# A change to a kernel

A Trainium2 kernel in raw Bass. Each change is traced through the code before it is run; then its result is given, and at the end why.

## The inputs

From the reference program:

~~~python
D_MODEL = 1024
BATCH = 1
SEQ = 512
DEPTH = 2
N_MIXERS = 2
N_A_LAYERS = (DEPTH + 1) // 2
N_B_LAYERS = DEPTH // 2
HG_EXPAND = 128
HG_HEADS = D_MODEL // HG_EXPAND
HG_KDIM = HG_EXPAND
HG_VDIM = D_MODEL // HG_HEADS
HG_CHUNK = 32
ATT_HEAD_DIM = 128
ATT_HEADS = D_MODEL // ATT_HEAD_DIM
DILATED_GROUPS = ((128, 1), (512, 4), (2048, 16))
N_GROUPS = len(DILATED_GROUPS)
ATT_QKV_COLS = N_GROUPS * 3 * ATT_HEADS * ATT_HEAD_DIM
ROPE_THETA = 500000.0
ROPE_DIM = ATT_HEAD_DIM // 4
D_FF = -(-(8 * D_MODEL) // (3 * 256)) * 256
NORM_EPS = 1e-6
ATT_HEADS_2 = 8
ATT_KV_HEADS = 2
ATT_HEAD_DIM_2 = 64
ATT_GROUP = ATT_HEADS_2 // ATT_KV_HEADS
WINDOW = 128
ATT_BLOCK = 128
ROPE_DIM_2 = ATT_HEAD_DIM_2 // 4
M_HEADS = 4
M_QK_DIM = 64
M_V_DIM = 128
M_CHUNK = 64
D_FF_2 = 4 * D_MODEL
EPS = 1e-6
ATT_Q_W = ATT_HEADS_2 * ATT_HEAD_DIM_2
ATT_KV_W = ATT_KV_HEADS * ATT_HEAD_DIM_2
M_QK_W = M_HEADS * M_QK_DIM
M_V_W = M_HEADS * M_V_DIM
D_IN = sum(IN_WIDTHS)
def setup_inputs(seed=0):
    out = dict(first_inputs(seed))
    for name, value in second_inputs(seed + 1).items():
        if name != "x":
            out[name + "_2"] = value
    return out
def setup_inputs(seed=0):
    import zlib
    import numpy as np
    out = dict(_drawn_inputs(seed))
    spreads = {}
    factors = {'norm_mix_2': 6.487,
     'att_q_norm_2': 8.0,
     'att_k_norm_2': 8.0,
     'att_sinks_2': 34.363,
     'm_head_norm_2': 8.0,
     'norm_ffn_2': 3.713}
    for name, (base, spread) in spreads.items():
        noise = np.random.default_rng([zlib.crc32(name.encode()), seed]).standard_normal(out[name].shape)
        drawn = base * np.exp(spread * noise) if base else spread * noise
        out[name] = jnp.asarray(drawn.astype(out[name].dtype))
    for name, factor in factors.items():
        out[name] = (out[name] * factor).astype(out[name].dtype)
    return out
~~~

## The kernel

This version passes the check below. Parts that the changes do not touch are left out, as marked.

~~~python
import concourse.bass as bass
import numpy as np
from concourse import mybir
from contextlib import ExitStack
F32 = mybir.dt.float32
F32R = mybir.dt.float32r
BF16 = mybir.dt.bfloat16
U16 = mybir.dt.uint16
I32 = mybir.dt.int32
ACT = mybir.ActivationFunctionType
ALU = mybir.AluOpType
AX = mybir.AxisListType.X
P = 128
# ... lines 14 to 16 left out
TB = S // P
# ... lines 18 to 26 left out
M_HEADS, M_CHUNK, M_DK = 4, 64, 64
# ... lines 28 to 33 left out
def constants():
# ... lines 35 to 48 left out
    q8 = np.zeros((P, 2))
    q8[:64, 0] = q8[64:, 1] = M_DK ** -0.5
    f["q8"] = q8
# ... lines 52 to 60 left out
    sel4 = np.zeros((P, M_HEADS, P))
    for h in range(M_HEADS):
# ... lines 63 to 69 left out
    tok = (4 * a_[None, :] + r_[:, None]).reshape(-1)
    qt, qa = tok[:, None], np.tile(a_, 4)[:, None]
# ... lines 72 to 88 left out
    at, where = 0, {}
# ... lines 90 to 93 left out
class Counts:
    def __init__(self, eng):
        self.eng, self.seen, self.given = eng, {}, {}
    def take(self, sem, n=1):
        self.seen[sem] = self.seen.get(sem, 0) + n
        self.eng.wait_ge(sem, self.seen[sem])
# ... lines 100 to 103 left out
    def give(self, ins, sem, n=1):
        ins.then_inc(sem, n)
        self.given[sem] = self.given.get(sem, 0) + n
    def made(self, sem, n):
        self.given[sem] = self.given.get(sem, 0) + n
    def own(self, sem):
        self.eng.wait_ge(sem, self.given[sem])
# ... lines 111 to 146 left out
def build(nc, a, out, where1, where2, where3, stop=None):
# ... lines 148 to 156 left out
    with ctx:
# ... lines 158 to 166 left out
        tmp = sb("tmp", [P, 8, S])
# ... lines 168 to 172 left out
        rstd, gbias = last_columns[:, 0:3 * TB].rearrange("p (a j) -> p a j", a=3), last_columns[0:M_HEADS, 12:16]
# ... lines 174 to 191 left out
        with ExitStack() as room:
            gate = sb("gate", [P, 16, S], F32, room)
            with ExitStack() as sub:
                z_km, z_vm = sb("z_km", [P, TB, 256], F32, sub), sb("z_vm", [P, TB, M_HEADS, P + 1], F32, sub)
                z_om, z_if = sb("z_om", [P, 4, S], F32, sub), sb("z_if", [M_HEADS, 2, S], F32, sub)
                srow = sb("srow", [M_HEADS, 8, 8], F32, sub)
# ... lines 198 to 201 left out
                with ExitStack() as sub2:
                    m_state = sb("m_state", [P, 7, P + 1], F32, sub2)
# ... lines 204 to 214 left out
        row = [cosT[0:M_HEADS, :], masks[0:M_HEADS, 2 * S:4 * S].bitcast(F32), sinT[0:M_HEADS, :],
               masks[0:M_HEADS, 0:2 * S].bitcast(F32)]
        decay_row, sdiag = sinT[64:64 + M_HEADS, :], srow[:, 0:M_HEADS, :]
        MAX_HI, MAX_LO, DECAY_HI, DECAY_LO = (slice(32 * i, 32 * i + M_HEADS) for i in range(4))
        mcol, sinks_neg = mod[:, 0:80], mod[:, 80:96]
        z_qm = yT[:, 6:8, :]
        G = ctx.enter_context(nc.psum_tensor("G", [P, 4, 512], F32))
        X = ctx.enter_context(nc.psum_tensor("X", [P, 4, 512], F32))
# ... lines 223 to 230 left out
        st = {k: sem("start_" + k) for k in ("columns", "columns_copied", "cond", "bounds", "std", "rstd", "x_transposed", "x_normed", "normed_transposed",
# ... lines 232 to 239 left out
        s_part, s_first, s_acc, s_mix = sem("half_tile_summed"), sem("first_square_ready"), sem("first_squares_added"), sem("mix_ready")
        s_h, s_n, s_uhi, s_u = sem("h_tile_ready"), sem("normed_tile_ready"), sem("u_hi_ready"), sem("u_ready")
        s_silu, s_ff, s_fhi, s_fr = sem("silu_ready"), sem("hidden_ready"), sem("hidden_hi_ready"), sem("hidden_split")
        d2p, d2a = sem("dve_made_for_pe"), sem("dve_made_for_act")
        a2d, a2p = sem("act_made_for_dve"), sem("act_made_for_pe")
        p2d, p2a = sem("pe_made_for_dve"), sem("pe_made_for_act")
        hs = {k: sem("hgrn_" + k) for k in ("logs", "sums", "decays", "ready", "scores", "masked", "k_end", "k_end_transposed", "k_end_copied", "updates",
                                            "states", "output", "squares", "std", "normed", "transposed", "scaled", "done")}
        ms = {k: sem("mlstm_" + k) for k in ("softplus", "rows", "rows_exp", "rows_upper", "rows_split", "rows_selected", "columns", "columns_copied", "k_transposed", "k_copied", "exponents", "weights_exp",
                                             "q_alone", "k_end", "scores", "decay", "weights", "q_decayed", "updates", "states",
                                             "output", "squares", "variance", "std", "normed", "transposed", "done")}
        ws = {k: sem("window_" + k) for k in ("q_squares", "k_squares", "q_sums", "k_sums", "q_std", "k_std", "q_scaled", "q_rotated", "k_rotated", "k_ready",
                                              "scores", "maximum", "weights", "normalized", "transposed", "copied", "output", "done", "sinks")}
        s_gate = sem("gates_ready")
        at = {k: sem("attention_" + k) for k in ("rotated", "scores", "maximum", "weights", "transposed", "copied",
                                                 "output", "scaled", "output_transposed", "done")}
        s_rope1, s_back, s_res, s_out = sem("first_rope_done"), sem("result_transposed"), sem("result_ready"), sem("result_written")
        c1 = lambda k: con1[:, where1[k][0]:where1[k][1]]
        ident, ones, halves, freq, sign, q8 = (c1(k) for k in ("ident", "ones", "half", "freq", "sign", "q8"))
        mk = lambda k, lo, hi: masks[:, where3[k][0] + lo:where3[k][0] + hi].bitcast(BF16)
        identb = mk("identb", 0, P)
# ... lines 261 to 265 left out
        out_view = X[:, 2:4, :].rearrange("p b (i c) -> p (b i) c", c=256)
# ... lines 267 to 270 left out
        blk = lambda j: slice(j * P, (j + 1) * P)
        PASSES = ((0, 0), (0, 1), (1, 0))
        SUM_COLS = 96
        sums_of = lambda bank: bank[:, 0:TB * SUM_COLS].rearrange("p (j c) -> p j c", c=SUM_COLS)
        z_run = lambda *parts: [(sum(n for _, n in parts[:i]), first, n) for i, (first, n) in enumerate(parts)]
        Z_COLUMNS = (z_run((Z["q_a"], 512)), z_run((Z["k_a"], P), (Z["o_m"], P), (Z["q_m"], 256)), z_run((Z["k_m"], 512)),
                     z_run((Z["v_m"] + 256, 256), (Z["v_a"], P), (Z["if"], 2 * M_HEADS)), z_run((Z["o_m"] + P, 3 * P)))
# ... lines 278 to 305 left out
        def win_start(u):
            return 26 + 2 * u
        def win_at(T, after):
            return [u for u in range(WIN_UNITS) if win_start(u) + after == T]
        def head_start(h):
            return 62 + 4 * h
        def heads_at(T, after):
# ... lines 313 to 318 stand in the diff
        HG_LOGS, HG_SCANS, HG_EXPS, HG_READY = ((17, 18), (33, 35)), (19, 20, 36, 37), (20, 21, 37, 40), (21, 22, 41, 42)
        HG_ADA = {ADA_FIRST: (2, 4, 10), ADA_FIRST + 1: (7, 9, 14), ADA_FIRST + 2: (12, 13, 18), ADA_FIRST + 3: (16, 17, 21),
                  ADA_FIRST + 4: (28, 33, 38), ADA_FIRST + 5: (44, 45, 47), ADA_FIRST + 6: (49, 53, 55), ADA_FIRST + 7: (57, 61, 63)}
        FIRST_ADA, FIRST_SUMS = (0, 2, 1, 3), (G[:, 3, 0:256], G[:, 3, 256:512], X[:, 3, 0:256], X[:, 2, 0:256])
        ON_PE = {0: 2, 1: 2, 2: 2}
        FIRST_COLS = 64
        first_raw = [t.rearrange("p (s k n) -> p s k n", s=2, k=4) for t in (flat(hg_q[:, :, :]), flat(hg_f[:, :, :]), flat(hg_v[:, :, :]), flat(hg_g[:, :, :]))]
# ... lines 326 to 344 left out
        half = [slice(0, 256), slice(256, 512)]
# ... lines 346 to 426 left out
        def _(sp):
# ... lines 428 to 456 left out
            for name in order:
# ... lines 458 to 463 left out
                if name in ("z0", "z1"):
                    if name == "z0":
                        sp.wait_ge(s_rope1, 1)
                    else:
                        sp.wait_ge(ms["decay"], M_HEADS)
# ... lines 469 to 499 left out
        def _(act):
# ... lines 501 to 533 left out
            def norm_tail(name):
# ... lines 535 to 553 left out
                def deviation(hf, bank):
                    n.take(s_sqd)
                    j = slice(2 * hf, 2 * hf + 2)
                    n.give(sc.activation(rstd[:, 0, j], sums_of(X[:, bank, :])[:, j, 0], ACT.Sqrt, bias=EPS, scale=1.0 / D), s_std)
# ... lines 558 to 560 left out
                def sum_squares(hf, i):
# ... lines 562 to 565 left out
                    k = slice(4 + 2 * i, 6 + 2 * i)
# ... lines 567 to 576 left out
                def new_h_squares(hf, i):
# ... lines 578 to 581 left out
                    k = slice(4 + 2 * i, 6 + 2 * i)
# ... lines 583 to 623 left out
                else:
                    n.own(s_first)
                    sum_squares(0, 0)
                    y_scale(0, slice(0, 512))
                    y_scale(1, slice(0, 512))
                    sum_squares(0, 1)
                    y_scale(2, slice(0, 512))
                    deviation(0, 0)
                    y_scale(3, slice(0, 512))
                    n.own(s_sq0)
# ... lines 634 to 691 left out
            def normed(k):
# ... lines 693 to 783 left out
            def attention(T):
# ... lines 785 to 800 left out
                for t in att_at(T, 6):
                    if t % TB == TB - 1:
                        h = t // TB
                        act.wait_ge(at["output_transposed"], h + 1)
                        sc.copy(yT[:, h, :].rearrange("p (i a r) -> p i a r", i=TB, r=4), X[:, 3, :].rearrange("p (i r a) -> p i a r", i=TB, r=4)).then_inc(at["done"], 1)
                        n.made(at["done"], 1)
            def attention_tick(T):
# ... lines 808 to 825 left out
                for k in ks:
                    act.wait_ge(at["done"], k + 1)
# ... lines 828 to 916 left out
            def z_ticks(l):
                z_freed[0] = plan[f"z{l}"]["mine"] + 20
                for T in range(8, Z_TICKS):
# ... lines 920 to 924 left out
                    if T == BR_TICK - 3:
                        act.wait_ge(s_inner, plan[f"zg{l}"]["inner0"] + plan[f"zg{l}"]["blocks"])
                        act.wait_ge(ws["done"], n.given[ws["done"]])
# ... lines 928 to 1031 left out
        def _(dve):
            n = Counts(dve)
            v = nc.vector
            tt, ts, stt = v.tensor_tensor, v.tensor_scalar, v.scalar_tensor_tensor
            def link(ins):
                n.give(ins, s_dve)
                n.own(s_dve)
# ... lines 1039 to 1117 left out
            def boundary(name):
# ... lines 1119 to 1214 left out
                def normed(hf, k):
# ... lines 1216 to 1241 left out
                else:
# ... lines 1243 to 1267 left out
                    normed(0, 3)
                    lower(0, 2)
                    normed(0, 4)
                    lower(0, 3)
                    for k in range(5, KT):
                        normed(0, k)
# ... lines 1274 to 1284 left out
                if c0 is not None:
                    n.own(s_h)
# ... lines 1287 to 1289 left out
                for k in range(KT):
                    normed(1, k)
# ... lines 1292 to 1295 left out
            def mixing(l, q):
                m0, c0, g0 = 48 * l + 24 * q, 32 * l + 16 * q, 32 * l + 16 * q
                stt(mix[:, c0:c0 + 8], mod[:, m0 + 8:m0 + 16], 1.0, cols_b[:, g0:g0 + 8], ALU.add, ALU.mult)
                return stt(mix[:, c0 + 8:c0 + 16], mod[:, m0 + 16:m0 + 24], 1.0, cols_b[:, g0 + 8:g0 + 16], ALU.add, ALU.mult)
# ... lines 1300 to 1309 left out
            n.take(st["std"])
# ... lines 1311 to 1349 left out
            n.give(ts(lbc[:, 1, :], lbc[:, 0, :], -1.0, 1.0, ALU.mult, ALU.add), st["bounds_ready"])
            n.take(s_in, 16 * 6)
            def hgrn(T):
# ... lines 1353 to 1362 left out
                    n.give(v.tensor_tensor_scan(hg_f[:, h, :], tmp[:, 6, :], hg_f[:, h, :], 0.0, ALU.mult, ALU.add), hs["sums"])
                for h in hg_pair(HG_READY, T):
# ... lines 1365 to 1369 left out
                    n.give(stt(hg_f[:, h, :], yT[:, 4 + h % 4, :], lbc[:, 1, h:h + 1], Di, ALU.mult, ALU.mult), hs["ready"])
# ... lines 1371 to 1373 left out
                for h in hg_at(T, 1):
                    n.take(hs["updates"])
                    link(v.tensor_copy(hg_state[:, 1, :], X[:, 0, 0:P]))
                    for c in range(1, 15):
                        ins = stt(hg_state[:, c + 1, :], hg_state[:, c, :], decay[:, h, c:c + 1], X[:, c % 4, blk(c // 4)], ALU.mult, ALU.add)
                        if c < 14:
                            link(ins)
                    n.give(ins, hs["states"])
                for h in hg_at(T, 4):
                    n.take(hs["std"])
# ... lines 1384 to 1386 left out
                    n.give(tt(by4(tmp[:, 5, :]), by4(X[:, 0, :]), rstd[:, 1, :].unsqueeze(2).broadcast_to([P, TB, P]), ALU.mult), hs["normed"])
                for h in hg_at(T, -1):
                    if h:
                        n.take(hs["k_end_transposed"])
                    n.own(hs["ready"])
# ... lines 1392 to 1396 left out
            def hg_gated(h):
                n.take(hs["scaled"])
                dve.wait_ge(s_free["act"], hg_landed("g", h))
                n.give(tt(hg_g[:, h, :], hg_q[:, h, :], hg_g[:, h, :], ALU.mult), hs["done"])
# ... lines 1401 to 1403 left out
            def hg_ticks():
                for T in range(HG_TICKS):
# ... lines 1406 to 1409 left out
                    elif T == 62:
                        n.own(hs["done"])
# ... lines 1412 to 1421 left out
                n.own(hs["done"])
# ... lines 1423 to 1425 left out
                n.own(hs["done"])
                hg_lower(7)
            def rope_tables():
# ... lines 1429 to 1435 left out
                link(ts(tmp[:, 0, :], tmp[:, 0, :], freq, None, ALU.mult))
                link(ts(tmp[:, 1, :], tmp[:, 0, :], float(1 / two_pi), magic, ALU.mult, ALU.add))
                link(ts(tmp[:, 1, :], tmp[:, 1, :], -magic, None, ALU.add))
                for c in (c_a, c_b, c_c):
                    link(stt(tmp[:, 0, :], tmp[:, 1, :], -c, tmp[:, 0, :], ALU.mult, ALU.add))
                n.give(ts(tmp[:, 2, :], tmp[:, 0, :], 3.1415925, -3.1415925, ALU.min, ALU.max), d2a)
                n.take(a2d)
                link(ts(sinT[:, :], sinT[:, :], sign, None, ALU.mult))
# ... lines 1444 to 1450 left out
            def attention(T):
                for t in att_at(T, 0):
# ... lines 1453 to 1456 left out
                    ts(stat[:, c + 1:c + 2], stat[:, c:c + 1], -ATT_SCALE, None, ALU.mult).then_inc(at["maximum"], 1)
                for t in att_at(T, 4):
                    c = 4 * (t % 2)
                    dve.wait_ge(at["output"], t + 1)
                    link(v.reciprocal(stat[:, c + 3:c + 4], stat[:, c + 2:c + 3]))
                    ts(att_o[t % 2], X[:, t % 2, 0:P], stat[:, c + 3:c + 4], None, ALU.mult).then_inc(at["scaled"], 1)
            def rotation(p, b, j, part):
# ... lines 1464 to 1467 left out
                if part == 0:
                    dve.wait_ge(s_free["act"], plan[f"at_qk{p}"]["mine"] + 4 * b + 2 * j + 2)
                    if n.given.get(at["rotated"]):
                        n.own(at["rotated"])
# ... lines 1472 to 1492 left out
            def window_keys(T, l):
                swap = [i + 8 if i < 8 else i - 8 if i < 16 else i for i in range(32)]
                if T == 8 and l == 0:
                    n.give(ts(sinks_neg, sinks[:, :], -1.0, None, ALU.mult), s_dve)
# ... lines 1497 to 1504 left out
                elif T == 20:
                    n.take(s_con2, 32)
                    n.own(s_dve)
                    link(stt(z_k[:, 0, :], z_k[:, 0, :], cols_b[:, KN + l:KN + l + 1], tmp[:, 4, :], ALU.mult, ALU.mult))
                    n.give(rope(z_k[:, 0:1, :], tmp[:, 4:5, :], swap, P, 1), ws["k_rotated"])
                elif T == 21:
                    for t in range(4):
                        ins = stt(z_q[:, t, :], z_q[:, t, :], cols_b[:, QN + l:QN + l + 1], tmp[:, t, :], ALU.mult, ALU.mult)
                    n.give(ins, ws["q_scaled"])
                elif T in (22, 24):
                    i = T - 22
                    n.own(ws["q_scaled"])
                    if i == 0:
                        n.own(ws["k_rotated"])
                    n.give(rope(z_q[:, i:i + 2, :], tmp[:, 4 + i:6 + i, :], swap, P, 2), ws["q_rotated"])
            def window(T, l):
# ... lines 1521 to 1526 left out
                for u in win_at(T, 0):
# ... lines 1528 to 1530 left out
                    link(stt(stat[:, c + 2:c + 4], stat[:, c:c + 2], -(SW_DIM ** -0.5), sinks_neg[:, h:h + 2], ALU.mult, ALU.min))
                    n.give(tt(stat[:, c + 6:c + 8], stat[:, c + 2:c + 4], sinks[:, h:h + 2], ALU.add), ws["maximum"])
            def m_gates(T):
# ... lines 1534 to 1536 left out
                wide = lambda t: t.unsqueeze(2).broadcast_to([M_HEADS, 8, M_CHUNK])
                g = srow[:, 0, :]
                if T == 42:
                    n.take(ms["softplus"])
                    link(ts(R[1], gf, 0.0, None, ALU.min))
# ... lines 1542 to 1562 left out
                elif T == 48:
                    link(v.tensor_tensor_scan(gf, R[3], R[2], 0.0, ALU.add, ALU.max))
                    ts(R[2], gf, -1.0, None, ALU.mult)
# ... lines 1566 to 1571 left out
                elif T == 54:
                    n.take(ms["rows_upper"])
                    tt(sdiag[:, :, :], srow[:, 6:7, :].broadcast_to([M_HEADS, M_HEADS, 8]),
                       sel4[0:M_HEADS, :].rearrange("p (h c) -> p h c", h=M_HEADS)[:, :, 0:8], ALU.mult)
                    tt(rows_r[MAX_LO, :], R[2], rows_r[MAX_HI, :].bitcast(F32), ALU.subtract)
                    n.give(tt(rows_r[DECAY_LO, :], decay_row, rows_r[DECAY_HI, :].bitcast(F32), ALU.subtract), ms["rows_split"])
                elif T == 60:
                    n.take(ms["columns"])
                    for i in range(3):
                        v.tensor_copy(mcol[:, 16 * i:16 * i + 16].rearrange("p (j h) -> p j h", j=TB),
# ... lines 1582 to 1592 stand in the diff
                    n.own(ms["columns_copied"])
                    q_alone(0)
                for h in heads_at(T, 0):
                    k_end(h)
                for h in heads_at(T, 1):
                    W = tmp[:, (0, 5)[h % 2], :]
                    n.take(ms["weights_exp"])
                    n.take(ms["scores"])
                    n.give(tt(W, W, X[:, 1, :], ALU.mult), ms["weights"])
# ... lines 1602 to 1618 stand in the diff
                for h in heads_at(T, 5):
                    n.take(ms["squares"])
                    den = out_view[:, :, P:P + 1].rearrange("p j o -> p (j o)")
                    link(ts(stat[:, 0:4], den, -1.0, None, ALU.mult))
                    link(tt(stat[:, 4:8], den, stat[:, 0:4], ALU.max))
                    link(tt(stat[:, 4:8], stat[:, 4:8], mcol[:, 32 + h:48:4], ALU.max))
                    link(stt(stat[:, 8:12], stat[:, 4:8], EPS, stat[:, 4:8], ALU.mult, ALU.mult))
                    n.give(stt(stat[:, 12:16], stat[:, 12:16], 1.0 / P, stat[:, 8:12], ALU.mult, ALU.add), ms["variance"])
                    n.take(ms["std"])
                    link(v.reciprocal(stat[:, 20:24], stat[:, 16:20]))
                    n.give(tt(yT[:, 4 + h, :].rearrange("p (j c) -> p j c", j=TB), out_view[:, :, 0:P],
                              stat[:, 20:24].unsqueeze(2).broadcast_to([P, TB, P]), ALU.mult), ms["normed"])
                for h in heads_at(T, 7):
# ... lines 1632 to 1634 left out
                    n.give(stt(yT[:, 4 + h, :], X[:, 3, :], cols_a[:, MHN + 4 * l + h:MHN + 4 * l + h + 1], z_om[:, h, :],
                               ALU.mult, ALU.mult), ms["done"])
# ... lines 1637 to 1658 left out
            def m_split(T):
                for k in M_SPLIT.get(T, ()):
                    n.own(ms["done"])
# ... lines 1662 to 1676 left out
            for name in order:
                if name == "hg":
                    hg_ticks()
                elif name in TAILS:
# ... lines 1681 to 1687 left out
                    n.own(s_mix)
# ... lines 1689 to 1717 left out
                elif name.startswith("z"):
                    v.memset(z_ift[:, :, :], 0.0)
                    n.give(v.memset(z_vm[:, :, :, P:P + 1], 1.0), d2a)
# ... lines 1721 to 1754 left out
        def _(pe):
            n = Counts(pe)
            mm, tr = nc.tensor.matmul, nc.tensor.transpose
# ... lines 1758 to 1778 left out
            def plain(name, b, x_hi, x_lo, tiles, x0, chunks, ms=range(4), tick=None):
                g = plan[name]
                for s in chunks:
# ... lines 1782 to 1785 left out
                    for m in ms:
# ... lines 1787 to 1803 left out
                        if joined and s == 0:
                            for f in range(4):
                                nc.tensor.matmul(G[:, m, blk(f)], hT[:, 4 + f, blk(m)], ident, start=f == 0, stop=False, is_transpose=True, skip_group_check=True)
                        for part in (spec if isinstance(spec, list) else [None]):
                            for k in range(nk):
# ... lines 1809 to 1812 left out
                                for iw, ix in PASSES:
                                    first = kk == 0 and (iw, ix) == (0, 0) and (part is None or part is spec[0]) and not joined
                                    last = kk == last_k and (iw, ix) == (1, 0)
                                    if part is None:
                                        c0, c1_ = spec or (m * P, m * P + P)
                                        ins = mm(G[0:c1_ - c0, m, :], w[iw][:, k, c0:c1_], xs[ix][:, x0(b) + kk, :],
                                                 start=first, stop=last, skip_group_check=True)
                                    else:
                                        tok, (c0, c1_), (o0, o1) = part
                                        ins = mm(G[:, m, o0:o1], tokens(xs[ix][:, kk, :], tok), w[iw][:, k, c0:c1_],
                                                 start=first, stop=last, skip_group_check=True)
# ... lines 1824 to 1827 left out
            def last_k_apart(name, b, x_hi, x_lo, x0, tick):
# ... lines 1829 to 1832 left out
                def step(m, k):
                    if m == 0:
                        pe.wait_ge(split_done, base + x0(b) + k + 1)
                    for iw, ix in PASSES:
                        ins = mm(G[:, m, :], w[iw][:, k, blk(m)], xs[ix][:, x0(b) + k, :], start=(k, iw, ix) == (0, 0, 0), stop=(k, iw, ix) == (3, 1, 0),
                                 skip_group_check=True)
# ... lines 1839 to 1846 left out
            def tokens(t, tok):
                return t[:, blk(tok)] if isinstance(tok, int) else t[:, tok]
            def half_step(name, hf, s, m, k, b, x_hi, x_lo):
                g, slot, kk = plan[name], slot_of(name, b, s), 4 * s + k
                w, xs = (w_hi[slot], w_lo[slot]), (x_hi, x_lo)
                for iw, ix in PASSES:
                    ins = mm(half_tile(hf, m), w[iw][:, k, m * P:m * P + P], xs[ix][:, kk, half[hf]],
                             start=m % 2 == 0 and kk == 0 and (iw, ix) == (0, 0), stop=kk == g["ktiles"] - 1 and (iw, ix) == (1, 0),
                             skip_group_check=True)
                return ins
            def tail(name, x_hi, x_lo):
# ... lines 1858 to 1860 left out
                bank = 2 if kind == "s" else 0
# ... lines 1862 to 1870 left out
                for hf in range(2):
                    for s in (s0, s0 + 1):
                        if hf == 0:
                            pe.wait_ge(s_lo, g["c0"] + g["chunks"] + s + 1)
                        for m in range(4):
# ... lines 1876 to 1899 left out
                            if at == (0, 1, 1):
                                n.take(s_acc)
                                column_sums(bank, tmp[:, 0, :], range(TB), True)
# ... lines 1903 to 1912 left out
            def column_sums(bank, sq, js, start):
                for j in js:
                    ins = mm(X[:, bank, SUM_COLS * j:SUM_COLS * j + SUM_COLS], sq[:, blk(j)], ones[:, 0:SUM_COLS], start=start and j == 0, stop=True,
                             skip_group_check=True)
# ... lines 1917 to 1947 left out
            def head(name, x_hi, x_lo, tiles):
# ... lines 1949 to 1953 left out
                for hf in range(2):
# ... lines 1955 to 1957 left out
                    for s in range(2):
# ... lines 1959 to 1968 left out
                        for k, ms in steps:
                            kk = 4 * s + k
                            pe.wait_ge(s_u, base + 8 * hf + kk + 1)
                            for m in ms:
                                if by_token:
                                    for iw, ix in PASSES:
                                        ins = mm(G[:, m, :], xs[ix][:, kk, blk(m)], w[iw][:, k, :], start=kk == 0 and (iw, ix) == (0, 0),
                                                 stop=kk == 7 and (iw, ix) == (1, 0), skip_group_check=True)
# ... lines 1977 to 1982 left out
                            done = ms[-1] == tiles_of[-1]
                            if hf and kk == 3 and done:
# ... lines 1985 to 1992 left out
                            elif kind == "d":
# ... lines 1994 to 1998 left out
                                elif kk == 5 and done:
                                    second_h_sums()
                                elif kk == 6 and not done:
# ... lines 2002 to 2004 left out
                            elif kk == 5 and done:
                                second_h_sums()
                            elif kk == 6 and not done:
# ... lines 2008 to 2010 left out
            def ada_sum(i):
# ... lines 2012 to 2014 left out
                for q in range(4):
                    ins = mm(X[:, 3, SUM_COLS * q:SUM_COLS * q + SUM_COLS], accs[:, i % 2, blk(q)], ones[:, 0:SUM_COLS], start=True, stop=True,
                             skip_group_check=True)
# ... lines 2018 to 2026 left out
            def first_direct(p):
                pe.wait_ge(s_ada_first[p][0], 16)
                for q in range(4):
                    for k in range(ON_PE[p]):
                        mm(FIRST_SUMS[p][:, FIRST_COLS * q:FIRST_COLS * q + FIRST_COLS], first_raw[p][:, 0, k, blk(q)],
                           cond[:, k:k + 1].broadcast_to([P, FIRST_COLS]), start=q == k == 0 and p != 1, stop=False, skip_group_check=True)
            def first_sum(p):
                pe.wait_ge(s_astep, 8 * p + 8)
                for q in range(4):
                    ins = mm(FIRST_SUMS[p][:, FIRST_COLS * q:FIRST_COLS * q + FIRST_COLS], first_acc(p)[:, blk(q)], ones[:, 0:FIRST_COLS],
                             start=p not in ON_PE and q == 0, stop=True, skip_group_check=True)
                ins.then_inc(s_asum, 1)
            def first_block(x_hi, x_lo):
                def step(s, m, k):
                    w, xs = (w_hi[s], w_lo[s]), (x_hi, x_lo)
                    for iw, ix in PASSES:
                        ins = mm(G[:, m, :], w[iw][:, k, blk(m)], xs[ix][:, 4 * s + k, :], start=(s, k, iw, ix) == (0, 0, 0, 0),
                                 stop=(s, k, iw, ix) == (1, 3, 1, 0), skip_group_check=True)
# ... lines 2045 to 2099 left out
            def hgrn(T):
# ... lines 2101 to 2103 left out
                for h in hg_at(T, 0):
                    n.take(hs["ready"])
                    for j in range(TB):
                        ins = mm(X[:, 2, blk(j)], hg_f[:, h, blk(j)], hg_q[:, h, blk(j)], start=True, stop=True, skip_group_check=True)
# ... lines 2108 to 2111 left out
                for h in hg_at(T, 1):
                    n.take(hs["k_end_copied"])
                    n.take(hs["masked"])
                    if h:
                        pe.wait_ge(hs["normed"], h)
# ... lines 2117 to 2121 left out
                    for c in range(15):
                        r = slice(32 * (c % 4), 32 * (c % 4) + 32)
                        ins = mm(X[:, c % 4, blk(c // 4)], tmp[r, 1, blk(c // 4)], hg_v[r, c // 4, blk(h)],
                                 start=True, stop=True, skip_group_check=True)
                    n.give(ins, hs["updates"])
                for h in hg_at(T, 3):
                    n.take(hs["states"])
                    for j in range(TB):
                        mm(X[:, 0, blk(j)], tmp[:, 2 + h % 2, blk(j)], hg_v[:, j, blk(h)], start=j == 0, stop=False, skip_group_check=True)
                    for c in range(1, 16):
                        r = slice(32 * (c % 4), 32 * (c % 4) + 32)
                        ins = mm(X[r, 0, blk(c // 4)], hg_q[:, h, 32 * c:32 * c + 32], hg_state[:, c, :],
                                 start=False, stop=c == 15, skip_group_check=True, tile_position=(0, 32 * (c % 4)))
                    n.give(ins, hs["output"])
                for h in [h for h in range(HG_HEADS) if hg_back(h) == T]:
                    n.take(hs["normed"])
# ... lines 2138 to 2140 left out
            def attention(T):
                for t in att_at(T, 5):
                    h, i = divmod(t, TB)
                    pe.wait_ge(at["scaled"], t + 1)
                    if i == 0 and h:
                        pe.wait_ge(at["done"], h)
# ... lines 2147 to 2149 left out
                for t in att_at(T, 0):
# ... lines 2151 to 2159 left out
                    mm(Sx[:, 0:hi - lo], identb, mk("dil", lo, hi), start=True, stop=False, skip_group_check=True)
                    for g in range(GROUPS):
                        c0, c1_ = (w0 + w1 * (g - 1), w0 + w1 * g) if g else (0, w0)
                        for r in range(4):
                            keys = k(g)[:, r:P * i + P:4] if g else k(0)[:, P * i + P - w0:P * i + P]
                            ins = mm(Sx[32 * r:32 * r + 32, c0:c1_], q(g)[:, P * i + r:P * i + P:4], keys,
                                     start=False, stop=True, skip_group_check=True, tile_position=(0, 32 * r))
                    ins.then_inc(at["scores"], 1)
                for t in att_at(T, 3):
# ... lines 2169 to 2171 left out
                    cols = lambda g: slice(g * D + h * P, g * D + (h + 1) * P)
                    pe.wait_ge(at["copied"], t + 1)
                    for g in (1, 2):
                        for r in range(4):
                            mm(X[32 * r:32 * r + 32, t % 2, 0:P], pt[0:w1, P * (nb + g - 1) + 32 * r:P * (nb + g - 1) + 32 * r + 32],
                               at_v[0:w1, r, cols(g)], start=g == 1, stop=False, skip_group_check=True, tile_position=(0, 32 * r))
                    for j in range(nb):
                        ins = mm(o, pt[:, blk(j)], at_v[:, i - nb + 1 + j, cols(0)], start=False, stop=j == nb - 1, skip_group_check=True)
                    ins.then_inc(at["output"], 1)
# ... lines 2181 to 2201 left out
            def out_piece(i):
# ... lines 2203 to 2211 left out
                for k in (k0, k0 + 1):
# ... lines 2213 to 2215 left out
                    for iw, ix in PASSES:
                        ins = mm(G[:, m, :], w[iw][:, k, blk(m)], xs[ix][:, kk, :], start=(kk, iw, ix) == (0, 0, 0), stop=False, skip_group_check=True)
                if i == 7:
                    ins.then_inc(s_inner, 1)
            def out_last():
# ... lines 2221 to 2223 left out
                for k in (2, 3):
                    pe.wait_ge(split_done, base + 4 + k + 1)
                    for m in range(4):
                        for iw, ix in PASSES:
                            ins = mm(G[:, m, :], w[iw][:, k, blk(m)], xs[ix][:, 4 + k, :], start=False, stop=(k, iw, ix) == (3, 1, 0), skip_group_check=True)
                        if k == 3:
                            ins.then_inc(s_tile, 1)
            def window_keys(T):
                if T in (11, 12):
                    if T == 11:
                        n.take(ws["q_squares"])
                    for t in range(2 * (T - 11), 2 * (T - 11) + 2):
                        ins = mm(X[:, t, :], halves, tmp[:, t, :], start=True, stop=True)
                    n.give(ins, ws["q_sums"])
                elif T == 15:
                    n.take(ws["k_squares"])
                    n.take(ws["q_std"], 2)
                    n.give(mm(X[:, 0, :], halves, tmp[:, 4, :], start=True, stop=True), ws["k_sums"])
            def window(T):
                for u in win_at(T, 0):
# ... lines 2244 to 2250 left out
                    for a_ in range(2):
                        mm(X[:, a_, 0:256], identb, mk("sw", 256 if i else 0, 512 if i else 256), start=True, stop=False, skip_group_check=True)
                    for a_ in range(2):
                        r = slice(64 * a_, 64 * a_ + 64)
                        ins = mm(X[:, a_, 0 if i else P:256], z_q[r, t, blk(i)], tmp[r, kv, lo:(i + 1) * P],
                                 start=False, stop=True, skip_group_check=True)
                    n.give(ins, ws["scores"])
                for u in win_at(T, 6):
                    t, i = divmod(u, 4)
                    kv, keys = t // 2, keys_of(i)
                    if i == 0 and u:
                        n.take(ws["done"])
                    for j, kb in enumerate(keys):
                        for a_ in range(2):
                            ins = mm(X[64 * a_:64 * a_ + 64, 3, blk(i)], z_v[:, kb, 64 * kv:64 * kv + 64], win_pt[u % 2][:, blk(a_ * len(keys) + j)],
                                     start=i == 0, stop=kb == i, skip_group_check=True, tile_position=(0, 64 * a_))
                    if i == 3:
                        n.give(ins, ws["output"])
# ... lines 2269 to 2276 left out
            def gate_columns(T):
# ... lines 2278 to 2282 left out
                for j in range(TB):
                    mm(X[:, 0, 68 * j:68 * j + 68], cosT[:, blk(j)], ident[:, 32:100], start=j == 0, stop=True, skip_group_check=True)
                ins = mm(X[:, 0, 272:304], ones[0:M_HEADS, 0:P], sdiag[:, :, :], start=False, stop=True, skip_group_check=True)
                n.give(ins, ms["columns"])
            def mlstm(T):
                for pr in range(2):
                    if T == 60 + pr:
                        if pr:
                            n.take(ws["copied"])
                        transposes(X[:, 1 + pr, :], lambda j: z_km[:, j, pr * P:(pr + 1) * P], TB, ms["k_transposed"])
# ... lines 2293 to 2312 stand in the diff
                    if h == 0:
# ... lines 2314 to 2322 stand in the diff
                for h in heads_at(T, 2):
                    if h == 0:
                        n.take(ms["k_copied"])
                    n.take(ms["k_end"])
# ... lines 2327 to 2336 stand in the diff
                window(T)
                gate_columns(T)
                mlstm(T)
            operand = {}
            def u_ready():
                operand[name] = (s_u, n.at(s_u))
                n.skip(s_u, KT * (2 if name in HEADS else 1))
# ... lines 2344 to 2347 left out
            def value_tiles(b, m):
                return [(m if b < 2 else slice(m, S, 4), (0, 512), (0, 512))]
            def z_tiles(b, m):
                if b == 2:
                    return [(m, (0, 512), (0, 512))]
                if b == 3:
                    return [(m, (0, 3 * P + 2 * M_HEADS), (0, 3 * P + 2 * M_HEADS))]
                return gate_rows if (b, m) == (4, 3) else None
            def gate_rows():
                for j in range(TB):
                    ins = tr(G[0:GATE_AT + M_HEADS, 3, blk(j)], z_ift[:, j, 0:GATE_AT + M_HEADS], ident)
# ... lines 2359 to 2370 left out
            for name in order:
# ... lines 2372 to 2403 left out
                elif name.startswith("br"):
                    u_ready()
                    linear(name, u_hi, u_lo, x0=lambda b: 0 if b < 2 else 4, tick=lambda t: z_steps(BR_TICK + t) if t <= 8 else None)
                    n.take(ms["done"])
# ... lines 2408 to 2446 left out
~~~

## The check

Each version is built for the chip and then run in the instruction-level simulator with its race detector on. The run must end, and the outputs must be finite and agree with the reference within bounds. A version can fail by a data race, a semaphore race, a deadlock, NaN or inf, wrong values, a read of memory that it has not written, or a refusal by the build. The simulator fills memory that was never written with NaN and refuses most reads of bytes that still belong to an earlier tile.

## Change 1, to the kernel above

~~~diff
--- before.py
+++ after.py
@@ -313,6 +313,8 @@
             return [h for h in range(M_HEADS) if head_start(h) + after == T]
         def keys_of(i):
             return (i - 1, i) if i else (0,)
+        def m_half(i):
+            return slice(64 * (i % 2), 64 * (i % 2) + 64)
         def m_bank(c):
             return (2, c // 2) if c % 2 else (c // 6, c // 2 % 3)
         HG, HG_TICKS = (("q", 0), ("f", 0), ("v", 0), ("f", 1), ("q", 1), ("v", 1), ("g", 0), ("g", 1)), 64
@@ -1582,11 +1584,11 @@
                                       X[:, 0, 0:272].rearrange("p (j c) -> p j c", j=TB)[:, :, 32 * i:32 * i + M_HEADS])
                     n.give(v.tensor_copy(mcol[:, 48:80], X[:, 0, 272:304]), ms["columns_copied"])
             def q_alone(h):
-                n.give(ts(tmp[:, 1, :], z_qm[:, h // 2, :], q8[:, h % 2:h % 2 + 1], None, ALU.mult), ms["q_alone"])
+                own = m_half(h)
+                n.give(ts(tmp[own, 1, :], z_qm[own, h // 2, :], M_DK ** -0.5, None, ALU.mult), ms["q_alone"])
             def k_end(h):
-                pr = h // 2
                 for j in range(TB):
-                    ins = ts(tmp[:, 3, blk(j)], z_km[:, j, pr * P:(pr + 1) * P], mcol[:, 16 + 4 * j + h:17 + 4 * j + h], None, ALU.mult)
+                    ins = ts(tmp[:, 3, 64 * j:64 * j + 64], z_km[:, j, 64 * h:64 * h + 64], mcol[:, 16 + 4 * j + h:17 + 4 * j + h], None, ALU.mult)
                 n.give(ins, ms["k_end"])
             def mlstm(T, l):
                 if T == 61:
@@ -1602,17 +1604,18 @@
                     qs = tmp[:, (2, 7)[h % 2], :]
                     n.take(ms["decay"])
                     n.own(ms["q_alone"])
-                    n.give(tt(qs, tmp[:, 1, :], X[:, 0, :], ALU.mult), ms["q_decayed"])
+                    n.give(tt(qs[m_half(h), :], tmp[m_half(h), 1, :], X[m_half(h), 0, :], ALU.mult), ms["q_decayed"])
                     if h + 1 < M_HEADS:
                         n.own(ms["q_decayed"])
                         q_alone(h + 1)
                 for h in heads_at(T, 3):
                     n.take(ms["updates"])
-                    link(v.tensor_copy(m_state[:, 0, :], X[:, 0, 0:P + 1]))
+                    own = m_half(h)
+                    link(v.tensor_copy(m_state[own, 0, :], X[own, 0, 0:P + 1]))
                     for c in range(1, 7):
                         bank, i = m_bank(c)
-                        ins = stt(m_state[:, c, :], m_state[:, c - 1, :], mcol[:, 48 + 8 * h + c:49 + 8 * h + c],
-                                  X[:, bank, (P + 1) * i:(P + 1) * (i + 1)], ALU.mult, ALU.add)
+                        ins = stt(m_state[own, c, :], m_state[own, c - 1, :], mcol[own, 48 + 8 * h + c:49 + 8 * h + c],
+                                  X[own, bank, (P + 1) * i:(P + 1) * (i + 1)], ALU.mult, ALU.add)
                         if c < 6:
                             link(ins)
                     n.give(ins, ms["states"])
@@ -2293,20 +2296,10 @@
                 for h in heads_at(T, 6):
                     n.take(ms["normed"])
                     transposes(X[:, 3, :], lambda j: yT[:, 4 + h, blk(j)], TB, ms["transposed"])
-                for h in heads_at(T, 4):
-                    n.take(ms["states"])
-                    n.take(ms["done"] if h else ws["done"])
-                    W, qs = tmp[:, (0, 5)[h % 2], :], tmp[:, (2, 7)[h % 2], :]
-                    for j in range(TB):
-                        mm(out_view[:, j, 0:P + 1], W[:, blk(j)], z_vm[:, j, h, :], start=j % 2 == 0, stop=False, skip_group_check=True)
-                    for c in range(1, 8):
-                        r = slice(64 * (c % 2), 64 * (c % 2) + 64)
-                        ins = mm(out_view[r, c // 2, 0:P + 1], qs[:, 64 * c:64 * c + 64], m_state[:, c - 1, :],
-                                 start=False, stop=c == 7, skip_group_check=True)
-                    n.give(ins, ms["output"])
                 for h in heads_at(T, 0):
-                    pr = h // 2
-                    if h == 0:
+                    if h:
+                        n.take(ms["states"])
+                    else:
                         n.take(ms["columns_copied"])
                         n.take(ms["k_copied"])
                     mm(X[:, 0, :], identb, mk("ml", 0, 512), start=True, stop=False)
@@ -2314,9 +2307,25 @@
                         n.take(ms["rows_selected"])
                     n.give(mm(X[:, 0, :], sel_max[:, blk(h)], rows_r[:, :], start=False, stop=True), ms["exponents"])
                     n.take(ms["q_alone"])
-                    for j in range(TB):
-                        ins = mm(X[:, 1, blk(j)], tmp[:, (4, 6)[pr], blk(j)], tmp[:, 1, blk(j)], start=True, stop=True, skip_group_check=True)
+                    own = m_half(h)
+                    for c in range(8):
+                        tok = slice(64 * c, 64 * c + 64)
+                        ins = mm(X[m_half(c), 1, tok], tmp[own, (4, 6)[h // 2], tok], tmp[own, 1, tok], start=True, stop=True,
+                                 skip_group_check=True, tile_position=(64 * (h % 2), 64 * (c % 2)))
                     n.give(ins, ms["scores"])
+                for h in heads_at(T, 4):
+                    if h == M_HEADS - 1:
+                        n.take(ms["states"])
+                    n.take(ms["done"] if h else ws["done"])
+                    own, W, qs = m_half(h), tmp[:, (0, 5)[h % 2], :], tmp[:, (2, 7)[h % 2], :]
+                    for c in range(8):
+                        r = m_half(c)
+                        mm(out_view[r, c // 2, 0:P + 1], W[r, 64 * c:64 * c + 64], z_vm[r, c // 2, h, :], start=c % 4 < 2, stop=False,
+                           skip_group_check=True, tile_position=(64 * (c % 2), 64 * (c % 2)))
+                    for c in range(1, 8):
+                        ins = mm(out_view[m_half(c), c // 2, 0:P + 1], qs[own, 64 * c:64 * c + 64], m_state[own, c - 1, :],
+                                 start=False, stop=c == 7, skip_group_check=True, tile_position=(64 * (h % 2), 64 * (c % 2)))
+                    n.give(ins, ms["output"])
                 for h in heads_at(T, 1):
                     n.take(ms["weights_exp"])
                     n.give(mm(X[:, 0, :], sel_decay[:, blk(h)], rows_r[:, :], start=True, stop=True), ms["decay"])
@@ -2327,10 +2336,10 @@
                     n.take(ms["weights"])
                     n.take(ms["q_decayed"])
                     for c in range(7):
-                        r = slice(64 * (c % 2), 64 * (c % 2) + 64)
+                        r = m_half(c)
                         bank, i = m_bank(c)
-                        ins = mm(X[:, bank, (P + 1) * i:(P + 1) * (i + 1)], tmp[r, 3, blk(c // 2)], z_vm[r, c // 2, h, :],
-                                 start=True, stop=True, skip_group_check=True)
+                        ins = mm(X[m_half(h), bank, (P + 1) * i:(P + 1) * (i + 1)], tmp[r, 3, 64 * (c // 2):64 * (c // 2) + 64], z_vm[r, c // 2, h, :],
+                                 start=True, stop=True, skip_group_check=True, tile_position=(64 * (c % 2), 64 * (h % 2)))
                     n.give(ins, ms["updates"])
             def z_steps(T):
                 window_keys(T)
~~~

### Trace

1. The diff, hunk by hunk.
- Hunk 1 adds `m_half(i)`: partitions 0:64 for even i, 64:128 for odd i.
- Hunk 2: `q_alone` writes only `tmp[own, 1, :]`, with an immediate scale; `k_end` writes `tmp[:, 3, 64*j:64*j+64]` from this head's 64 columns of `z_km`.
- Hunk 3: `qs`, `m_state` and the reads of X banks 0, 1, 2 narrow to the head's half.
- Hunk 4: the PE output block (offset 4) is removed from its place; offset 0 now takes `ms["states"]` when h > 0.
- Hunk 5: scores become eight 64x64 matmuls into `X[m_half(c), 1, tok]`; the output block returns after offset 0, as tiled matmuls into `out_view` (X banks 2 and 3), and takes `states` only for h = 3.
- Hunk 6: the update matmuls write `X[m_half(h), bank, ...]` with tile positions.

2. Counts on `states`. `head_start(h)` gives 62, 66, 70, 74. Before, offset 4 took `states` for h = 0..3 at T = 66, 70, 74, 78, ahead of offset 0 of the next head in the same tick. Now offset 0 of h = 1, 2, 3 takes values 1, 2, 3 at T = 66, 70, 74, and offset 4 of h = 3 takes value 4 at T = 78. DVE gives once per head at offset 3, so four gives meet four takes. The output block of head h follows the take of value h+1 in its tick, so `m_state` is complete, and the exponent matmul into bank 0 follows DVE's reads of the update banks.

3. A cycle from the new order? At T = 66 PE now takes `q_alone` value 2 before it gives `output` of head 0. DVE gives that at offset 1 of head 0 (T = 63), earlier in its stream. At T = 70 PE gives `transposed`-side work at other ticks (offset 6 is T = 68) and takes `done` after giving `scores`; DVE gives `done` of head 0 at T = 69, which needs only PE work of T = 68. No cycle in the printed lines; the ACT side is left out.

4. Tile positions against start partitions. Scores: operands start at 64*(h%2), output at 64*(c%2), position `(64*(h%2), 64*(c%2))`. W matmuls: operands `W[r]`, `z_vm[r]` and output `r`, position (64*(c%2), 64*(c%2)). State matmuls: operands at `own`, output `m_half(c)`. Updates: operands at `r`, output `m_half(h)`. All four agree with row = operand start, column = output start. Shapes: lhsT [64, 64], rhs [64, 129] or [64, 64], output 64 partitions.

5. Data layout. `k_end` puts block j at columns 64j:64j+64; the update for chunk c reads `tmp[r, 3, 64*(c//2):+64]`: c = 0 reads rows 0:64, columns 0:64; c = 3 rows 64:128, columns 64:128; c = 6 rows 0:64, columns 192:256. Each is written. `qs[own]` and `m_state[own]` are written on exactly the half that is read. The DVE inputs of each narrowed instruction all start on the same partition.

6. Row tiles within a bank, updates. `m_bank`: c = 0, 2, 4 go to bank 0, c = 6 to bank 1, all row tile 0; c = 1, 3, 5 go to bank 2, all row tile 64. Each bank sees one row tile here. Scores use one row tile per head.

7. Row tiles within a bank, output block. The Trainium skill, PSUM — Partial Sum Buffer, states that two TensorE writes from different row tiles of one tiling mode into the same bank and quadrant collide, that column tiles on disjoint partitions may share a bank, and that software must synchronise row tiles. `out_view[:, j]` is bank 2 + j//2, columns 256*(j%2). The W matmuls: c = 0 row tile 0 into bank 2 partitions 0:64; c = 1 row tile 64 into bank 2 partitions 64:128; c = 2 as c = 0 at column 256; c = 4..7 the same in bank 3. Among themselves they keep one row tile per quadrant. The state matmuls then use row tile `64*(h%2)` for every c. For h = 0, c = 1: row tile 0 writes bank 2, partitions 64:128, columns 0:129, the bytes that W matmul c = 1 wrote from row tile 64. For h = 0, c = 5 and 7 do the same in bank 3, against W matmuls c = 5 and 7. For h = 1, c = 2 writes partitions 0:64 from row tile 64 over a row tile 0 write. Is anything between the two loops? The W matmuls carry no increment and PE waits on nothing between `for c in range(8)` and `for c in range(1, 8)`. Queue order does not separate them: the Trainium skill, TensorE: Matmul & The Clock Gate, states that matmuls on different row groups run concurrently, a few ns apart in start. Before the change both loops contracted over all 128 rows, so no second row tile existed. This is an unsynchronised PSUM write pair, first at T = 66.

8. Scores against earlier PE writes to bank 1. Update c = 6 of head 0 (row tile 0) is separated from the scores of head 1 (row tile 64) by the `states` take. The output block's first writes to banks 2 and 3 follow `states` and `done`. These pairs are closed.

9. Accumulation flags. `start=c % 4 < 2` is set on c = 0, 1 (bank 2, each half) and c = 4, 5 (bank 3); c = 2, 3, 6, 7 find cleared bits and overwrite; the state matmuls add where bits are set. In the updates and scores each matmul is a single write, so clearing bits is harmless. The values are right if the writes are ordered.

10. Unwritten part of bank 1. The scores fill only `X[m_half(c), 1, tok]`: columns 0:64 on partitions 0:64, columns 64:128 on 64:128, and so on. `tt(W, W, X[:, 1, :], ALU.mult)` reads the whole bank. For h = 0 the rest was written at T = 60 by `transposes(X[:, 1 + pr, :], ...)`, and later by update c = 6, so it is stale but finite, under the same tensor X. The products land in blocks of W that `W[r, 64*c:64*c+64]` never reads. No NaN and no unwritten read follows.

11. Bank 0 against DVE. The exponent matmuls of head h+1 now precede the output of head h at T = 66; DVE's reads of `out_view` at offset 5 sit behind `squares`. The scores of head 1 overwrite bank 1 after `states` value 1, which DVE gives after its W multiply at T = 63. `tmp[own, 1]` of the next head is written after `scores` was taken. These are ordered.

12. Weighing. Counts, shapes, positions, flags and written bytes close. The one open place is step 7: state matmuls from one row tile accumulate into the bank and quadrant just written from the other row tile, with no wait, for every head. It is present on every schedule and met first at head 0's output. The forecast is a PSUM conflict reported as a data race; a pass remains possible if the detector treats the in-order matmuls as separated.

Verdict before the run: it fails with a data race (chance of passing: 27 in 100).

### Result

The version failed with a data race.

~~~text
PsumBankConflict: PSUM bank conflict (core 0): PE WRITE(X) and the earlier PE WRITE(X) both use PSUM bank 6, partitions 64-95, and nothing orders them: the earlier instruction is PE instruction #9392 and engine PE is only synchronized with PE instructions through #9354. PSUM collision: two Tensor Engine matmuls from different row tiles (stationary operands at SBUF partitions 64 and 0, tiling mode 64x64) write the same PSUM bank quadrant (partitions 64-127 and 64-127) without ordering. The PE array runs different row tiles of one tiling mode concurrently; on trn2 this is NRT error 1004 (PSUM_COLLISION) at 4 or more fp32 columns per matmul and silently wrong sums at 1-2 columns.
Prior Instruction I-18894 :  PE Matmult out=[dt.float32@X_set+132352:[[2048, 64], [1, 129]]] in=[dt.float32@z_vm_set+132612:[[2064, 64], [1, 129]], dt.float32@tmp_set+262336:[[4096, 64], [1, 64]]] start_tensor_calc=False stop_tensor_calc=False tile_size=(64, 64) tile_position=(64, 64) 
Current Instruction I-18899 :  PE Matmult out=[dt.float32@X_set+132096:[[2048, 64], [1, 129]]] in=[dt.float32@m_state_set:[[903, 64], [1, 129]], dt.float32@tmp_set+1088:[[4096, 64], [1, 64]]] start_tensor_calc=False stop_tensor_calc=False tile_size=(64, 64) tile_position=(0, 64) 
~~~

## Trying a fix

Step 7 found it. I-18899 is the head 0, c = 1 state matmul (`tmp_set+1088`, row tile 0); I-18894 is W matmul c = 3 (row tile 64). Both write bank 6, which is X bank 2. A completion wait must stand between the loops.

~~~diff
--- before.py
+++ after.py
@@ -252,4 +252,5 @@
                                               "scores", "maximum", "weights", "normalized", "transposed", "copied", "output", "done", "sinks")}
         s_gate = sem("gates_ready")
+        s_inside = sem("mlstm_inside_chunks")
         at = {k: sem("attention_" + k) for k in ("rotated", "scores", "maximum", "weights", "transposed", "copied",
                                                  "output", "scaled", "output_transposed", "done")}
@@ -2321,6 +2322,8 @@
                     for c in range(8):
                         r = m_half(c)
-                        mm(out_view[r, c // 2, 0:P + 1], W[r, 64 * c:64 * c + 64], z_vm[r, c // 2, h, :], start=c % 4 < 2, stop=False,
+                        ins = mm(out_view[r, c // 2, 0:P + 1], W[r, 64 * c:64 * c + 64], z_vm[r, c // 2, h, :], start=c % 4 < 2, stop=False,
                            skip_group_check=True, tile_position=(64 * (c % 2), 64 * (c % 2)))
+                    n.give(ins, s_inside)
+                    n.own(s_inside)
                     for c in range(1, 8):
                         ins = mm(out_view[m_half(c), c // 2, 0:P + 1], qs[own, 64 * c:64 * c + 64], m_state[own, c - 1, :],
~~~

The last W matmul raises `s_inside` on completion and PE waits for it, so all eight W writes land before any state matmul. Only PE uses the semaphore, so no other count shifts and no cycle arises. Later bank reuse sits behind `normed`, `done` or `states`. One more semaphore must fit, and left-out ACT lines could hide a second fault; a pass is likelier than not. Chance of passing: 82 in 100.

The patched version passed the check.

The pass confirms that the conflict goes once every W matmul has completed before the state matmuls; the patched version was not run on a chip. It cures the fault and keeps the change. In the printed order, "A completion wait must stand between the loops" holds for heads 0 and 2, whose first state matmul conflicts; heads 1 and 3 need the wait only before c = 2, since their c = 1 shares the row tile of its quadrant's W writers.

## Why change 1 failed

The rule is the one that step 7 takes from the Trainium skill's PSUM page: matmuls from different row tiles of one tiling mode may not write one bank and quadrant unordered. It goes by bank and quadrant, so disjoint columns do not help.

A chip would meet the fault too: overlapping writes of 129 columns raise error 1004 according to the message (not run).

The trace in hindsight. Step 7 decided it, by the right rule and at the right instruction. It paired the state matmul c = 1 of head 0 with W matmul c = 1 on the same bytes; the message names W matmul c = 3, at other columns of that bank and quadrant. The result settles the doubt of step 12: the detector does not treat PE queue order as separation between different row tiles of one tiling mode that write one bank and quadrant. Step 3 left the ACT side unread. The patched version adds only one semaphore, with its increment and its wait in the output block, and the check reports no second fault in it.

To carry over. When a change splits full-array matmuls into row tiles, list for each PSUM bank and quadrant the row tile of every matmul that writes it. Wherever the row tile changes within one tiling mode, the later write must be ordered after the earlier one has completed, even if the columns differ.
